# A change to a kernel

A Trainium2 kernel in raw Bass. Each change is traced through the code before it is run; then its result is given, and at the end why.

## The inputs

From the reference program:

~~~python
D_MODEL = 1024
BATCH = 1
SEQ = 1024
DEPTH = 1
D_MIX = D_MODEL
D_LRU = D_MIX // 2
D_SGU = D_MIX - D_LRU
LRU_HEADS = 8
LRU_HEAD_DIM = D_LRU // LRU_HEADS
CONV_WIDTH = 4
LRU_C = 8.0
SGU_HEADS = 8
SGU_HEAD_DIM = D_SGU // SGU_HEADS
CHUNK = 128
N_EXPERTS = 32
TOP_K = 4
D_EXPERT = D_MODEL
SWIGLU_ALPHA = 1.702
SWIGLU_LIMIT = 7.0
EXPERT_BLOCK = 128
EPS = 1e-6
kernel_name = 'hymba_style_rglru_sgu_moe_adaln_layer'
_drawn_inputs = setup_inputs
def setup_inputs(seed: int = 0) -> dict:
    key = jax.random.key(seed)
    ks = jax.random.split(key, 32)
    f32 = jnp.float32
    L = DEPTH
    def nrm(k, shape, scale):
        return jax.random.normal(k, shape, f32) * scale
    def gain(k, shape):
        return 1.0 + 0.1 * jax.random.normal(k, shape, f32)
    a0 = jax.random.uniform(ks[12], (L, D_LRU), f32, 0.9, 0.999)
    a_base = a0 ** (1.0 / LRU_C)
    lru_lambda = jnp.log(a_base) - jnp.log1p(-a_base)
    return {
        'x': nrm(ks[0], (BATCH, SEQ, D_MODEL), 1.0),
        'c': nrm(ks[1], (BATCH, D_MODEL), 1.0),
        'ada_w': nrm(ks[2], (L, D_MODEL, 6 * D_MODEL), 0.5 * D_MODEL ** -0.5),
        'ada_b': nrm(ks[3], (L, 6 * D_MODEL), 0.02),
        'norm1_g': gain(ks[4], (L, D_MODEL)),
        'w_in': nrm(ks[5], (L, D_MODEL, 2 * D_MIX), D_MODEL ** -0.5),
        'conv_w': nrm(ks[6], (L, CONV_WIDTH, D_LRU), CONV_WIDTH ** -0.5),
        'conv_b': nrm(ks[7], (L, D_LRU), 0.02),
        'lru_wr': nrm(ks[8], (L, LRU_HEADS, LRU_HEAD_DIM, LRU_HEAD_DIM), LRU_HEAD_DIM ** -0.5),
        'lru_br': nrm(ks[9], (L, D_LRU), 0.1),
        'lru_wi': nrm(ks[10], (L, LRU_HEADS, LRU_HEAD_DIM, LRU_HEAD_DIM), LRU_HEAD_DIM ** -0.5),
        'lru_bi': nrm(ks[11], (L, D_LRU), 0.1),
        'lru_lambda': lru_lambda,
        'sgu_ln_g': gain(ks[13], (L, D_SGU)),
        'sgu_ln_b': nrm(ks[14], (L, D_SGU), 0.02),
        'sgu_w': nrm(ks[15], (L, SGU_HEADS, CHUNK, CHUNK), 0.5 * CHUNK ** -0.5),
        'sgu_b': 1.0 + nrm(ks[16], (L, SGU_HEADS, CHUNK), 0.1),
        'gnorm_lru_g': gain(ks[17], (L, D_LRU)),
        'gnorm_sgu_g': gain(ks[18], (L, D_SGU)),
        'w_out': nrm(ks[19], (L, D_MIX, D_MODEL), D_MIX ** -0.5),
        'norm2_g': gain(ks[20], (L, D_MODEL)),
        'router_w': nrm(ks[21], (L, D_MODEL, N_EXPERTS), D_MODEL ** -0.5),
        'router_b': nrm(ks[22], (L, N_EXPERTS), 0.01),
        'exp_w_gu': nrm(ks[23], (L, N_EXPERTS, D_MODEL, 2 * D_EXPERT), D_MODEL ** -0.5),
        'exp_b_gu': nrm(ks[24], (L, N_EXPERTS, 2 * D_EXPERT), 0.02),
        'exp_w_down': nrm(ks[25], (L, N_EXPERTS, D_EXPERT, D_MODEL), D_EXPERT ** -0.5),
        'exp_b_down': nrm(ks[26], (L, N_EXPERTS, D_MODEL), 0.02),
        'final_g': gain(ks[27], (D_MODEL,)),
    }
def setup_inputs(seed=0):
    import zlib
    import numpy as np
    out = dict(_drawn_inputs(seed))
    spreads = {}
    factors = {'conv_b': 2.976,
     'lru_br': 7.272,
     'lru_bi': 4.824,
     'sgu_ln_g': 5.187,
     'sgu_ln_b': 50.203,
     'router_b': 4.954,
     'exp_b_gu': 8.0,
     'exp_b_down': 8.0,
     'sgu_b': 3.448}
    for name, (base, spread) in spreads.items():
        noise = np.random.default_rng([zlib.crc32(name.encode()), seed]).standard_normal(out[name].shape)
        drawn = base * np.exp(spread * noise) if base else spread * noise
        out[name] = __import__('jax').numpy.asarray(drawn.astype(out[name].dtype))
    for name, factor in factors.items():
        out[name] = (out[name] * factor).astype(out[name].dtype)
    return out
~~~

## The kernel

This version passes the check below. Parts that the changes do not touch are left out, as marked.

~~~python
from contextlib import ExitStack
import concourse.bass as bass
from concourse import mybir
F32 = mybir.dt.float32
BF16 = mybir.dt.bfloat16
I32 = mybir.dt.int32
ACT = mybir.ActivationFunctionType
ALU = mybir.AluOpType
AX = mybir.AxisListType
P = 128
D = 1024
S = 1024
KT = D // P
TT = S // P
BANK = 512
DL = 512
CT = DL // P
NE = 32
TOPK = 4
SLOTS = 128
NB = S // SLOTS
UNIT = 32
UMAX = SLOTS // UNIT
MAX_ITEMS = NE + S * TOPK // SLOTS
MAX_UNITS = NE + S * TOPK // UNIT
ROUND = float(2 ** 23)
# ... lines 27 to 30 left out
TRASH = SLOTS
SEMW = 16
# ... lines 33 to 40 left out
SH1, SC1, G1, SH2, SC2, G2 = (8 * i for i in range(6))
DENSE = [("ada", 0), ("ada", 1), ("ada", 2), ("ada", 3), ("win", 0), ("ada", 4), ("ada", 5), ("win", 1),
         ("ada", 6), ("ada", 7), ("win", 2), ("ada", 8), ("ada", 9), ("win", 3), ("ada", 10), ("ada", 11),
         ("wout", 0), ("wout", 1)]
DENSE_AT = {key: n for n, key in enumerate(DENSE)}
# ... lines 46 to 53 stand in the diff
TURNED_AFTER = {3: (0, 1, 2), 4: (3,), 5: (4,), 6: (5,), 7: (7,)}
def bank_jobs():
    jobs = [("cols", 0, "dve")]
    jobs += [("mod", j, "dve") for j in range(4)]
    jobs += [("zT", (k, th), "dve" if k % 2 else "act") for th in range(2) for k in range(KT)]
    jobs += [("xa", (m, th), "dve") for m in range(CT) for th in range(2)]
    jobs += [("g1row", q, "dve") for q in range(2)]
# ... lines 61 to 106 left out
BANKS = 8
# ... lines 108 to 115 left out
def build(nc, ins, out):
    x, c, ada_w, ada_b = ins["x"][0], ins["c"], ins["ada_w"][0], ins["ada_b"]
    w_in, w_out = ins["w_in"][0], ins["w_out"][0]
    w_gu, w_down = ins["exp_w_gu"][0], ins["exp_w_down"][0]
# ... lines 120 to 123 left out
    with ExitStack() as ctx:
        def sb(name, shape, dt=F32):
            return ctx.enter_context(nc.sbuf_tensor(name, shape, dt))
        def sem(name):
            return ctx.enter_context(nc.semaphore(name))
        big = sb("big", [P, 6, 4096])
        r1 = sb("r1", [P, 8192])
        r2 = sb("r2", [P, 16384])
        psum = ctx.enter_context(nc.psum_tensor("psum", [P, BANKS, BANK], F32))
# ... lines 133 to 150 left out
        router_s = s5[:, 2560:2816].rearrange("p (k e) -> p k e", k=KT)
        shift_w = s5[:, 2816:3072].rearrange("p (k e) -> p k e", k=KT)
        shift_sum = s5[:, 3072:3104]
        lgT_sb = s5[:, 3104:3360].rearrange("p (h n) -> p h n", h=2)
        zT = r1[:, :].rearrange("p (k n) -> p k n", k=KT)
# ... lines 156 to 163 left out
        z2T = r2[:, 4096:8192].rearrange("p (k n) -> p k n", k=KT)
        z_quarters = r2[:, 0:1024].rearrange("p (u n) -> p u n", u=UMAX)
        z_blocks = r2[:, 1024:2048].rearrange("p (u k n) -> p u k n", u=UMAX, k=KT)
        izT = r2[:, 2048:3072].rearrange("p (k n) -> p k n", k=KT)
        actT = r2[:, 3072:4096].rearrange("p (u k n) -> p u k n", u=UMAX, k=KT)
# ... lines 169 to 173 left out
        y_sb = r2[:, 6656:7680].rearrange("p (u n) -> p u n", u=UMAX)
        bias_rows = r2[:, 8192:8192 + 2 * BIAS]
        onehot = r2[:, 9728:10240].bitcast(BF16).rearrange("p (t n) -> p t n", t=TT)
        repeat = r2[:, 10240:10496].bitcast(BF16).rearrange("p (u i n) -> p u i n", u=UMAX, i=4)
        quarter_of = r2[:, 11008:11008 + LISTS * UMAX].bitcast(I32)
        gate_of = r2[:, 11392:11392 + LISTS * UMAX]
        iota_s = r2[:, 12288:13312]
        gate_tab = r2[:, 13312:14080].bitcast(BF16).rearrange("p (e t i) -> p e t i", e=NE, t=TT)
        consts_b = s5[:, 3840:4096].bitcast(BF16)
        rt = r2[:, 14592:16384]
        rank = rt[:, 1088:1344].rearrange("p (t e) -> p t e", t=TT)
# ... lines 185 to 191 stand in the diff
        prow = r2[:, 0:P]
        cols = sb("cols", [P, NROWS])
        cact = sb("cact", [P, KT])
        mod = sb("mod", [P, 48])
        scale1 = sb("scale1", [P, KT])
        affine2 = sb("affine2", [P, 2, KT])
        scale2 = affine2[:, 0, :]
        gacc = sb("gacc", [P, 2, 512])
        g1row = sb("g1row", [P, D])
# ... lines 201 to 208 left out
        bn2 = sb("bn2", [P, TT, 2])
        rb_rows = sb("rb_rows", [P, NE])
        g2_rows = sb("g2_rows", [P, 256])
        first6 = sb("first6", [P, TT, 6], BF16)
        ident_b = sb("ident_b", [P, TABLE], BF16)
# ... lines 214 to 220 stand in the diff
        slot_quarter = sb("slot_quarter", [P, 2, UMAX])
        quarter = sb("quarter", [P, 1])
        shift2 = sb("shift2", [P, 2, KT])
        cur6 = g1row[:, 384:408].bitcast(BF16).rearrange("p (t i) -> p t i", t=TT)
        lst_b = g1row[:, 408:411].bitcast(BF16)
        rows6 = g1row[:, 416:440].rearrange("p (u i) -> p u i", i=6)
        row_t = g1row[:, 440:452].rearrange("p (a u) -> p a u", a=3)
        gate_cur = g1row[:, 452:456]
        gather_idx = sb("gather_idx", [P, UMAX], I32)
        scatter_idx = sb("scatter_idx", [P, UMAX], I32)
# ... lines 231 to 273 left out
        bias_in = sem("bias_in")
# ... lines 275 to 280 left out
        items_filled = sem("items_filled")
        first_in = [sem(f"first_in{u}") for u in range(UMAX)]
        first_blocked = sem("first_blocked")
        first_made = [sem(f"first_made{c}") for c in range(2)]
        exp_made = sem("exp_made")
        top_made = sem("top_made")
# ... lines 287 to 292 stand in the diff
        hot_made = sem("hot_made")
        list_made = sem("list_made")
        list_read = sem("list_read")
        idx_made = sem("idx_made")
        rows_in = sem("rows_in")
# ... lines 298 to 320 left out
        fing_in = sem("fing_in")
        fin_sum = sem("fin_sum")
        fin_root = sem("fin_root")
        fin_rstd = sem("fin_rstd")
        fin_scaled = sem("fin_scaled")
# ... lines 326 to 332 stand in the diff
            with eng.If_lt(units, u + 1):
                eng.nop()
            with eng.Else():
                body()
                eng.nop()
        def bank_of(n):
            return psum[:, n % BANKS, :]
        def wait_drained(eng, n):
            who, count = drained_by(n)
            eng.wait_ge(act_drained if who == "act" else dve_drained, count)
        LAST_ACT = sum(j[2] == "act" for j in JOBS)
        LAST_DVE = sum(j[2] == "dve" for j in JOBS)
        def gu_slab(k):
            at = (k % 2) * 2048
            return big[:, SLOT_OF_PAIR[k // 2], at:at + 2048]
        def down_slab(f):
            at = (f % 4) * D
            return big[:, SLOT_OF_PAIR[4 + f // 4], at:at + D]
        def chunk_tile(q):
            if q < 8:
                return gu_slab(q)
            at = (q % 2) * 2048
# ... lines 355 to 362 stand in the diff
            for name, rows in PARAM_ROWS:
                src = ins[name]
                pat = {2: "a (r p) -> (a r) p", 3: "a w (r p) -> (a w r) p"}[len(src.shape)]
                sp_.dma_start(prow[ROW[name]:ROW[name] + rows, :], src.rearrange(pat, p=P)).then_inc(param_in, SEMW)
            for n, (kind, j) in enumerate(DENSE):
                if n == DENSE_SLOTS:
                    for t in range(TT):
                        sp_.dma_start(x_rows[:, t, :], x[t * P:(t + 1) * P, :]).then_inc(x_in[t], SEMW)
                if n >= DENSE_SLOTS:
                    old, i = DENSE[n - DENSE_SLOTS]
                    if old == "ada":
                        sp_.wait_ge(gemv_made, i + 1)
                    else:
                        last = ("v", TT - 1) if i == 3 else (("xa", "ya", "u")[i], (CT - 1, 1))
                        sp_.wait_ge(filled, JOB[last] + 1)
                w = {"ada": ada_w, "win": w_in, "wout": w_out}[kind]
                sp_.dma_start(ring((kind, j)), w[:, j * 512:(j + 1) * 512].rearrange("(k p) n -> p k n", p=P)
                              ).then_inc(dense_in[n % DENSE_SLOTS], SEMW)
            sp_.wait_ge(filled, JOB[("v", TT - 1)] + 1)
            for t in range(TT):
# ... lines 383 to 397 stand in the diff
                    sp_.wait_ge(gemv_made, 12)
                if q == 4:
                    sp_.wait_ge(filled, JOB[("ssq", (1, 1))] + 1)
                if q == 6:
                    sp_.wait_ge(filled, JOB[("wo", (TT - 1, 1))] + 1)
                    sp_.wait_ge(hs_out, SEMW * (2 + TT))
# ... lines 404 to 427 stand in the diff
                          ).then_inc(fing_in, SEMW)
            units = sp_.value_load(items_i[0:1, CUM_UNITS + NE - 1:CUM_UNITS + NE], min_val=NE, max_val=MAX_UNITS)
            sp_.wait_ge(acc_out, units * SEMW + SEMW * TT)
            for t in range(TT):
                sp_.dma_start(h_rows[:, t, :], acc_rows[t * P:(t + 1) * P, :]).then_inc(fin_in[t], SEMW)
            for t in range(TT):
                sp_.wait_ge(fin_made, t + 1)
                sp_.dma_start(out_rows[t * P:(t + 1) * P, :], h_rows[:, t, :]).then_inc(stored, SEMW)
            sp_.wait_ge(stored, SEMW * TT)
        @block.gpsimd
        def _(pool):
            chain = [0]
            def link(ins_):
                chain[0] += 1
                ins_.then_inc(pool_chain, 1)
                pool.wait_ge(pool_chain, chain[0])
            link(pool.memset(ident[:, :], 0.0))
            link(pool.affine_select(out=ident[:, :], in_=ident[:, :], compare_op=ALU.not_equal, fill=1.0, base=0,
# ... lines 446 to 448 left out
            link(pool.affine_select(out=before[:, :], in_=before[:, :], compare_op=ALU.is_gt, fill=0.0, base=0,
                                    pattern=[[1, P]], channel_multiplier=-1))
            link(pool.tensor_copy(before_b, before[:, :]))
            link(pool.tensor_copy(ones_b, ones[:, :]))
            link(pool.tensor_copy(ident_b[:, :], ident[:, 0:TABLE]))
# ... lines 454 to 456 left out
            link(pool.iota(iota_e[:, :], pattern=[[1, NE]], base=0, channel_multiplier=0,
                           allow_small_or_imprecise_dtypes=True))
            link(pool.iota(pidx[:, :], pattern=[[0, 1]], base=0, channel_multiplier=1,
# ... lines 460 to 475 left out
            pool.dma_start(wm_raw, ins["sgu_w"][0].rearrange("h t s -> t h s")).then_inc(wm_in, SEMW)
            for s in range(2):
                for bd, w in ((wr_bd, "lru_wr"), (wi_bd, "lru_wi")):
                    pool.dma_start(bd[64 * s:64 * s + 64, :, 64 * s:64 * s + 64],
                                   ins[w][0].rearrange("(c s) i o -> s i c o", s=2)[s]).then_inc(mixpar_in, SEMW)
# ... lines 481 to 483 left out
            for dst, src in ((ln_g, "sgu_ln_g"), (ln_b, "sgu_ln_b")):
                pool.dma_start(dst, ins[src].broadcast_to([P, DL])).then_inc(mixpar_in, SEMW)
            pool.dma_start(router_w, ins["router_w"][0].rearrange("(k p) e -> p k e", p=P)).then_inc(mixpar_in, SEMW)
            pool.wait_ge(const_made, 1)
            for rows in (hs_rows, acc_rows):
                pool.dma_start(rows[S:S + P, :].rearrange("p (a n) -> p a n", a=4),
                               zero[:, :].unsqueeze(1).broadcast_to([P, 4, 256])).then_inc(hs_out, SEMW)
            pool.wait_ge(filled, JOB[("zT", (KT - 1, 1))] + 1)
            pool.dma_start(g1row[:, :], ins["ada_b"][0:1, 2 * D:3 * D].broadcast_to([P, D])).then_inc(rowpar_in, SEMW)
            pool.dma_start(rb_rows[:, :], ins["router_b"].broadcast_to([P, NE])).then_inc(rowpar_in, SEMW)
# ... lines 494 to 510 left out
            pool.dma_start(shift2[:, :, :], shift_rows.rearrange("a (p k) -> p a k", k=KT)).then_inc(shift2_made, SEMW)
# ... lines 512 to 536 left out
            def gather(turn, step):
                pool.wait_ge(idx_made, turn + 1)
                pool.wait_ge(z_blocked, turn)
# ... lines 540 to 561 left out
            pool.wait_ge(items_ready, 1)
# ... lines 563 to 587 left out
            pool.wait_ge(rows_in, (total + 1) * (UMAX * SEMW))
        @block.scalar
        def _(act):
            chain = [0]
            def link(ins_):
                chain[0] += 1
                ins_.then_inc(act_chain, 1)
                act.wait_ge(act_chain, chain[0])
# ... lines 596 to 685 left out
            def turned(t):
# ... lines 687 to 689 left out
                at = (t % 4) * P
# ... lines 691 to 702 left out
            def modulate(turn, half):
                act.wait_ge(z_blocked, turn + 1)
# ... lines 705 to 718 left out
            act.wait_ge(first_blocked, 1)
# ... lines 720 to 723 left out
            for half in range(2):
                modulate_first(half, 1, UMAX).then_inc(z_made[half], 1)
            act.wait_ge(items_ready, 1)
# ... lines 727 to 752 left out
        def _(pe):
# ... lines 754 to 761 left out
            def mod_cols(j):
                b = open_bank("mod", j)
                pe.wait_ge(gemv_made, j + 1)
                for i in range(4):
                    last = pe.matmul(b[:, i:i + 1], gacc[:, j % 2, i * P:(i + 1) * P], ones[:, 0:1],
                                     start=(i == 0), stop=True, skip_group_check=True)
                last.then_inc(filled, 1)
# ... lines 769 to 772 left out
            def gate_2_row(q):
                b = open_bank("g2row", q)
                pe.wait_ge(gemv_made, 10 + q + 1)
                for i in range(2):
                    at = 32 * (2 * q + i)
                    last = pe.matmul(b[at:at + 32, 0:256], ones[:, 0:UNIT], gacc[:, q, 256 * i:256 * i + 256],
                                     start=True, stop=True, skip_group_check=True)
                last.then_inc(filled, 1)
            def project(name, key, m, th):
                b = open_bank(name, (m, th))
                w = ring(key)
                for k in range(KT):
                    last = pe.matmul(b, w[:, k, m * P:(m + 1) * P], zT[:, k, th * 512:(th + 1) * 512],
                                     start=(k == 0), stop=(k == KT - 1))
                last.then_inc(filled, 1)
# ... lines 788 to 790 left out
            pe.transpose(b[:, 0:NROWS], prow[0:NROWS, :], ident[0:NROWS, 0:NROWS]).then_inc(filled, 1)
            for j in range(4):
                mod_cols(j)
            for th in range(2):
                pe.wait_ge(x_scaled, 4 * th + 4)
                for k in range(KT):
                    b = open_bank("zT", (k, th))
                    for i in range(4):
                        last = pe.transpose(b[:, i * P:(i + 1) * P], x_rows[:, 4 * th + i, k * P:(k + 1) * P], ident[:, :])
                    last.then_inc(filled, 1)
            dense_ready(("win", 0))
            for who, drained in (("act", act_drained), ("dve", dve_drained)):
                pe.wait_ge(drained, drained_before(JOB[("zT", (KT - 1, 1))], who))
# ... lines 804 to 809 left out
            for q in range(2):
                b = open_bank("wm", q)
                for i in range(4):
                    last = pe.transpose(b[:, i * P:(i + 1) * P], wm_raw[:, 4 * q + i, :], ident[:, :])
                last.then_inc(filled, 1)
# ... lines 815 to 821 left out
            def sum_squares(grp, th):
                b = open_bank("ssq", (grp, th))
                if (grp, th) == (1, 0):
                    pe.wait_ge(squares, 2 * grp + th + 1)
                    for ct in range(CT):
                        last = pe.matmul(b, ones[:, :], lru_t[:, ct, th * 512:(th + 1) * 512],
                                         start=(ct == 0), stop=(ct == CT - 1))
                    last.then_inc(filled, 1)
# ... lines 830 to 854 left out
            def mix(t):
                pe.wait_ge(v_affine, t + 1)
                b = open_bank("mix", t)
                for hp in range(4):
                    for s in range(2):
                        h = 2 * hp + s
                        last = pe.matmul(b[64 * s:64 * s + 64, hp * P:(hp + 1) * P], v_rows[:, t, h * 64:(h + 1) * 64],
                                         wmT[:, h, :], start=(hp == 0), stop=True, skip_group_check=True)
                last.then_inc(filled, 1)
            for t in range(TT):
                b = open_bank("v", t)
                for k in range(KT):
                    last = pe.matmul(b, zT[:, k, t * P:(t + 1) * P], ring(("win", 3))[:, k, :],
                                     start=(k == 0), stop=(k == KT - 1))
                last.then_inc(filled, 1)
# ... lines 870 to 878 left out
            def turn_half(t, half):
                b = open_bank("z2T", (t, half))
                for k in range(4 * half, 4 * half + 4):
                    at = (k % 4) * P
                    last = pe.transpose(b[:, at:at + P], h_rows[:, t, k * P:(k + 1) * P], ident[:, :])
                last.then_inc(filled, 1)
# ... lines 885 to 888 left out
            def logits(th):
                b = open_bank("lgT", th)
                for half in range(2):
                    wait_drained(pe, JOB[("z2T", (4 * th + 3, half))])
                    for k in range(4 * half, 4 * half + 4):
                        for j in range(4):
                            last = pe.matmul(b[32 * j:32 * j + 32, 0:P], router_s[:, k, :], z2T[:, k, j * P:(j + 1) * P],
                                             start=(k == 0), stop=(k == KT - 1), skip_group_check=True)
                last.then_inc(filled, 1)
            def logits_by_token(th):
                b = open_bank("lg", th)
                wait_drained(pe, JOB[("lgT", th)])
                pe.transpose(b[:, 0:P], lgT_sb[:, th, :], ident[:, :]).then_inc(filled, 1)
            def rank_part(th):
                b = bank_of(JOB[("rank", 0)])
                for t in range(TT + 1):
                    for u in range(4 * th, min(t, 4 * th + 3) + 1):
                        last = pe.matmul(b[:, t * NE:(t + 1) * NE], before_b if u == t else ones_b, sel_b[:, u, :],
                                         start=(t == 0 and u == 0), stop=(u == min(t, TT - 1)), skip_group_check=True)
                return last
            for t in range(TT):
                for dh in range(2):
# ... lines 911 to 915 left out
                    for ct in range(2 * CT):
                        src = yaT if ct < CT else uT
                        last = pe.matmul(b, src[:, ct % CT, t * P:(t + 1) * P], ring(("wout", dh))[:, ct, :],
                                         start=(ct == 0), stop=(ct == 2 * CT - 1))
                    last.then_inc(filled, 1)
# ... lines 921 to 931 left out
                if t == 1:
                    b = open_bank("lbias", 0)
                    pe.wait_ge(shift_summed, 1)
                    pe.matmul(b[:, 0:NE], ones[:, :], shift_sum, start=True, stop=True).then_inc(filled, 1)
# ... lines 936 to 952 left out
            def make_list(n, release=None):
# ... lines 954 to 956 left out
                for t in range(TT):
                    values = first6[:, t, :] if isinstance(n, int) and n == 1 else cur6[:, t, :]
                    last = pe.matmul(psum[:, 6, 0:6], onehot[:, t, :], values,
                                     start=(t == 0), stop=(t == TT - 1), skip_group_check=True)
                    if t == 0 and release is not None:
                        last.then_inc(release, 1)
                last.then_inc(list_made, 1)
            def repeat_rows(n, release=None):
# ... lines 965 to 967 left out
                for u in range(UMAX):
                    ins_ = pe.matmul(psum[:, 7, 6 * u:6 * u + 6], repeat[:, u, :, :].rearrange("p i n -> p (i n)"),
                                     lst_b, start=(u == 0), stop=True, skip_group_check=True)
                    if u == 0 and release is not None:
                        ins_.then_inc(release, 1)
                ins_.then_inc(rows_repeated, 1)
# ... lines 974 to 989 stand in the diff
                pe.wait_ge(sem_, level)
            def gate_and_linear(u, half, release=None, first=False, between=None):
                for k in range(4 * half, 4 * half + 4):
                    if u == 0:
                        pe.wait_ge(w_arrived[k], SEMW if first else arrived)
                    rhs = gu_slab(k).rearrange("p (a n) -> p a n", a=2)
                    for j in range(4):
                        last = pe.matmul(psum[32 * j:32 * j + 32, u, :].rearrange("p (a n) -> p a n", a=2),
                                         izT[:, k, u * UNIT:(u + 1) * UNIT], rhs[:, :, 256 * j:256 * j + 256],
                                         start=(k == 0), stop=(k == KT - 1), skip_group_check=True)
                        if release is not None and k == 4 * half and j == 0:
                            last.then_inc(release, 1)
                    if between is not None:
                        between(k % 4)
                if half == 1:
                    last.then_inc(gu_made, 1)
            def down(u):
                for f in range(KT):
# ... lines 1008 to 1011 left out
                    if u == 0 and f % 2 == 0:
                        pe.wait_ge(w_arrived[8 + f // 2], arrived)
                    for i in range(4):
                        ins_ = pe.matmul(psum[32 * i:32 * i + 32, 4 + u % 2, 0:256],
                                         actT[:, u, f, :], down_slab(f)[:, 256 * i:256 * i + 256],
                                         start=(f == 0), stop=(f == KT - 1), skip_group_check=True)
                ins_.then_inc(dn_made, 1)
# ... lines 1019 to 1048 stand in the diff
                gate_and_linear(1, 0)
            def first_1b():
                gate_and_linear(1, 1)
            def first_2a():
                gate_and_linear(2, 0)
            def first_2b():
                gate_and_linear(2, 1)
            def first_3a():
                gate_and_linear(3, 0)
            def first_3b():
                gate_and_linear(3, 1)
# ... lines 1060 to 1072 left out
            last_item = pe.snap(total - 1)
            def gate_and_linear_of(g):
                pe.wait_ge(z_made[0], g + 1)
                gate_and_linear(0, 0)
                def first_3():
                    gate_and_linear(3, 0)
                def first_2():
                    gate_and_linear(2, 0)
# ... lines 1081 to 1115 left out
        def _(dve):
            chain = [0]
            def link(ins_):
                chain[0] += 1
                ins_.then_inc(dve_chain, 1)
                dve.wait_ge(dve_chain, chain[0])
# ... lines 1122 to 1262 left out
            def normalise_v(half):
# ... lines 1264 to 1272 left out
                for t in range(4 * half, 4 * half + 4):
                    dve.tensor_scalar(v_rows[:, t, :], v_rows[:, t, :], bn2[:, t, 0:1], rstd[:, t:t + 1],
                                      ALU.subtract, ALU.mult).then_inc(v_normed, 1)
            def gate_sgu(half):
                for t in range(4 * half, 4 * half + 4):
                    b = take("mix", t)
                    tmp = gacc[:, t % 2, :].rearrange("p (h t) -> p h t", h=4)
# ... lines 1280 to 1283 left out
                    dve.tensor_tensor(u, u, tmp, ALU.mult).then_inc(sgu_made, 1)
# ... lines 1285 to 1302 left out
            dve.tensor_reduce(shift_sum, shift_w.rearrange("p k e -> p e k"), AX.X, ALU.add).then_inc(shift_summed, 1)
# ... lines 1304 to 1313 left out
            def turned(t):
                b = take("z2T", (t, 1))
                at = (t % 4) * P
                dve.tensor_copy(z2T[:, 4:8, at:at + P], b.rearrange("p (k n) -> p k n", k=4)).then_inc(dve_drained, 1)
# ... lines 1318 to 1320 left out
            def select(th):
# ... lines 1322 to 1324 left out
                dve.tensor_tensor(lg36[:, tiles, 0:NE], b[:, 0:P].rearrange("p (t e) -> p t e", t=4),
                                  rstd[:, tiles].unsqueeze(2).broadcast_to([P, 4, NE]), ALU.mult).then_inc(dve_drained, 1)
# ... lines 1327 to 1339 left out
            for t in range(TT):
# ... lines 1341 to 1351 left out
                if t == 1:
                    b = take("lbias", 0)
                    dve.tensor_tensor(rb_rows[:, :], b[:, 0:NE], rb_rows[:, :], ALU.add).then_inc(dve_drained, 1)
# ... lines 1355 to 1369 left out
            before_of = b[:, 0:TT * NE].rearrange("p (t e) -> p t e", t=TT)
# ... lines 1371 to 1375 left out
            dve.tensor_tensor(onehot, iota_s[:, 0:SLOTS].unsqueeze(1).broadcast_to([P, TT, SLOTS]),
                              rank[:, :, 0:1].broadcast_to([P, TT, SLOTS]), ALU.is_equal).then_inc(hot_made, 1)
            link(dve.tensor_copy(run_off[:, :], b[:, TT * NE:(TT + 1) * NE]))
            link(dve.scalar_tensor_tensor(out=rank[:, :, 1:NE], in0=before_of[:, :, 1:NE], scalar=1.0,
                                          in1=sel_b[:, :, 1:NE], op0=ALU.add, op1=ALU.mult))
            def read_list(n):
                dve.wait_ge(list_made, n)
                dve.tensor_copy(lst_b, psum[:, 6, 0:6]).then_inc(list_read, 1)
            def rows_here(n, step):
                dve.wait_ge(rows_repeated, n)
                step(dve.tensor_copy(rows6, psum[:, 7, 0:6 * UMAX].rearrange("p (u i) -> p u i", i=6)))
                dve.sem_inc(rows_taken, 1)
            def make_idx(turn, step):
                step(dve.scalar_tensor_tensor(out=row_t[:, 0, :], in0=rows6[:, :, 0], scalar=float(4 * P),
# ... lines 1390 to 1392 left out
                dve.scalar_tensor_tensor(out=quarter_of[:, bass.ds(turn * UMAX, UMAX)], in0=row_t[:, 0, :],
                                         scalar=quarter[:, 0:1], in1=row_t[:, 1, :], op0=ALU.add, op1=ALU.add
                                         ).then_inc(idx_made, 1)
            def make_gates(turn, step):
                step(dve.tensor_tensor(row_t[:, 2, :], rows6[:, :, 4], rows6[:, :, 5], ALU.add))
                step(dve.tensor_tensor(gate_of[:, bass.ds(turn * UMAX, UMAX)], rows6[:, :, 3], row_t[:, 2, :], ALU.add))
            read_list(1)
            rows_here(1, link)
            make_idx(0, link)
# ... lines 1402 to 1429 stand in the diff
            link(dve.tensor_reduce(items_e, tmp, AX.X, ALU.add))
            link(dve.tensor_tensor(item_b, pidx[:, 0:1], items_b, ALU.subtract))
            link(dve.tensor_scalar(item_b, item_b, float(NB - 1), 0.0, ALU.min, ALU.max))
            link(dve.scalar_tensor_tensor(out=spare, in0=items_e, scalar=float(UMAX), in1=units_e,
                                          op0=ALU.mult, op1=ALU.subtract))
            link(dve.tensor_tensor(over, spare, items_e, ALU.subtract))
            link(dve.scalar_tensor_tensor(out=over, in0=over, scalar=0.0, in1=item_b, op0=ALU.max, op1=ALU.min))
            link(dve.tensor_tensor(less, spare, item_b, ALU.min))
            link(dve.tensor_tensor(less, less, over, ALU.add))
            link(dve.scalar_tensor_tensor(out=item_s, in0=item_b, scalar=float(UMAX), in1=less,
                                          op0=ALU.mult, op1=ALU.subtract))
            link(dve.tensor_scalar(item_s, item_s, float((NB - 1) * UMAX), 0.0, ALU.min, ALU.max))
# ... lines 1442 to 1444 left out
            link(dve.tensor_tensor(less, spare, item_b, ALU.is_gt))
            link(dve.tensor_tensor(next_b, spare, next_b, ALU.is_gt))
            link(dve.tensor_tensor(last_b, spare, last_b, ALU.is_gt))
            link(dve.tensor_tensor(less, less, next_b, ALU.add))
# ... lines 1449 to 1463 stand in the diff
                                       [:, bass.ds(e * (TT * 6), TT * 6)].rearrange("p (t i) -> p t i", t=TT))
            def make_onehot(turn):
                start = item_value(dve, IT_START, turn, 0, (NB - 1) * UMAX)
                e = item_value(dve, IT_E, turn, 0, NE - 1)
                slots = iota_s[:, bass.ds(start * UNIT, SLOTS)]
                ranks = rank.rearrange("p t e -> p (t e)")[:, bass.DynSlice(e, TT, step=NE)]
                current(e)
                dve.tensor_tensor(onehot, slots.unsqueeze(1).broadcast_to([P, TT, SLOTS]),
                                  ranks.unsqueeze(2).broadcast_to([P, TT, SLOTS]), ALU.is_equal).then_inc(hot_made, 1)
            def block_rows(turn):
                dve.wait_ge(rows_in, turn * (UMAX * SEMW))
                dve.wait_ge(z_made[0], turn)
                dve.wait_ge(z_made[1], turn)
                dve.transpose(z_blocks, z_quarters.rearrange("p u (n k) -> p u k n", k=KT)
# ... lines 1478 to 1494 left out
            with dve.Fori(0, total) as g:
                count_ = [0]
                def step(ins_):
                    count_[0] += 1
                    ins_.then_inc(dve_chain, 1)
# ... lines 1500 to 1507 stand in the diff
                    gate_u, lin_u = gate_sb[:, u % 2, :], lin_sb[:, u % 2, :]
                    dve.wait_ge(gu_made, prior + (u + 1))
                    dve.tensor_tensor(gate_u, psum[:, u, 0:256], bias_rows[:, bass.ds(bias_at, 256)], ALU.add
                                      ).then_inc(gate_biased, 1)
                    dve.scalar_tensor_tensor(out=lin_u, in0=psum[:, u, 256:512], scalar=1.0,
                                             in1=bias_rows[:, bass.ds(bias_at + 256, 256)], op0=ALU.add, op1=ALU.add
# ... lines 1514 to 1524 left out
                    dve.transpose(actT[:, u, :, :], act_sb[:, u % 2, :].rearrange("p (n k) -> p k n", k=KT)).then_inc(at_made, 1)
                def result(u):
                    dve.wait_ge(dn_made, prior + (u + 1))
                    dve.tensor_tensor(y_sb[:, u, :], psum[:, 4 + u % 2, 0:256],
                                      bias_rows[:, bass.ds(bias_at + 512, 256)], ALU.add).then_inc(dn_drained, 1)
# ... lines 1530 to 1536 stand in the diff
                def activate_2():
                    activate(2)
                    by_units(dve, units, 3, activate_3)
                def activate_1():
                    activate(1)
# ... lines 1542 to 1547 left out
                step(dve.tensor_copy(gate_cur, gate_of[:, bass.ds(g * UMAX, UMAX)]))
# ... lines 1549 to 1567 left out
_INS = ['x', 'c', 'ada_w', 'ada_b', 'norm1_g', 'w_in', 'conv_w', 'conv_b', 'lru_wr', 'lru_br', 'lru_wi', 'lru_bi',
        'lru_lambda', 'sgu_ln_g', 'sgu_ln_b', 'sgu_w', 'sgu_b', 'gnorm_lru_g', 'gnorm_sgu_g', 'w_out', 'norm2_g',
        'router_w', 'router_b', 'exp_w_gu', 'exp_b_gu', 'exp_w_down', 'exp_b_down', 'final_g']
def kernel(**inputs):
# ... lines 1572 to 1576 left out
    arrays, ins = {}, {}
    for name in _INS:
        a = _np.ascontiguousarray(inputs[name])
        arrays[f"in_{name}_dram"] = a
        ins[name] = nc.dram_tensor(f"in_{name}_dram", a.shape, _mybir.dt.from_np(a.dtype), kind="ExternalInput").ap()
# ... lines 1582 to 1585 left out
~~~

## The check

Each version is built for the chip and then run in the instruction-level simulator with its race detector on. The run must end, and the outputs must be finite and agree with the reference within bounds. A version can fail by a data race, a semaphore race, a deadlock, NaN or inf, wrong values, a read of memory that it has not written, or a refusal by the build. The simulator fills memory that was never written with NaN and refuses most reads of bytes that still belong to an earlier tile.

## Change 1, to the kernel above

~~~diff
--- before.py
+++ after.py
@@ -46,8 +46,11 @@
 DENSE_SLOTS = 4
 CHUNKS = 12
 SLOT_OF_PAIR = (2, 3, 4, 0, 1, 5)
-IT_E, IT_START, IT_UNITS, IT_BEFORE = range(4)
-CUM_ITEMS, CUM_UNITS = 4 * P, 4 * P + NE
+WORDS = 5
+IT_E, IT_START, IT_UNITS, IT_BEFORE, IT_PLACE = range(WORDS)
+WORD = 96
+CUM_ITEMS, CUM_UNITS, EXPERT_AT = WORDS * WORD, WORDS * WORD + NE, WORDS * WORD + 2 * NE
+KEY = 64.0
 TABLE = MAX_ITEMS + 8
 BIAS = 768
 LISTS = MAX_ITEMS + 3
@@ -185,7 +188,7 @@
         before_b = consts_b[:, 0:P]
         ones_b = consts_b[:, P:2 * P]
         sel_b = consts_b[:, 2 * P:2 * P + TT * NE].rearrange("p (t e) -> p t e", t=TT)
-        items_i = rt[0:1, 0:CUM_UNITS + NE].bitcast(I32)
+        items_i = rt[0:1, 0:EXPERT_AT + NE].bitcast(I32)
         ident = sb("ident", [P, P])
         ones = sb("ones", [P, P])
         before = lru_t[:, 0, 0:P]
@@ -214,7 +217,10 @@
         run_off = g1row[:, 0:32]
         it_f = g1row[:, 32:352].rearrange("p (i e) -> p i e", i=10)
         it_c = g1row[:, 352:368]
-        it_b = g1row[:, 368:370].bitcast(BF16)
+        it_b = g1row[:, 368:371].bitcast(BF16)
+        it_p = g1row[:, 460:468]
+        placed = g1row[:, 472:504].bitcast(BF16)
+        at_place = g1row[:, 512:576]
         pidx = sb("pidx", [P, 1])
         iota_e = sb("iota_e", [P, NE])
         tokpart = sb("tokpart", [P, TT, 3])
@@ -287,6 +293,8 @@
         sel_made = sem("sel_made")
         rsum_made = sem("rsum_made")
         gates_made = sem("gates_made")
+        places_made = sem("places_made")
+        places_filled = sem("places_filled")
         item_f_made = sem("item_f_made")
         items_ready = sem("items_ready")
         w_arrived = [sem(f"w_arrived{q}") for q in range(CHUNKS)]
@@ -326,7 +334,7 @@
         fin_made = sem("fin_made")
         stored = sem("stored")
         def item_value(eng, what, g, low, high):
-            return eng.value_load(items_i[0:1, bass.ds(g + what * P, 1)], min_val=low, max_val=high)
+            return eng.value_load(items_i[0:1, bass.ds(g + what * WORD, 1)], min_val=low, max_val=high)
         def item_count(eng):
             return eng.value_load(items_i[0:1, CUM_ITEMS + NE - 1:CUM_ITEMS + NE], min_val=NE, max_val=MAX_ITEMS)
         def by_units(eng, units, u, body):
@@ -355,8 +363,8 @@
             return big[:, SLOT_OF_PAIR[q // 2], at:at + 2048].rearrange("p (k n) -> p k n", k=2)
         def chunk_source(e, q):
             if q < 8:
-                return w_gu[e].rearrange("(p k) n -> k p n", k=KT)[q]
-            return w_down[e].rearrange("(p k) n -> p k n", k=KT)[:, 2 * (q - 8):2 * (q - 8) + 2, :]
+                return w_gu[bass.ds(e, 1)].rearrange("o (p k) n -> k (o p) n", k=KT)[q]
+            return w_down[bass.ds(e, 1)].rearrange("o (p k) n -> (o p) k n", k=KT)[:, 2 * (q - 8):2 * (q - 8) + 2, :]
         block = ctx.enter_context(nc.Block())
         @block.sync
         def _(sp_):
@@ -383,15 +391,15 @@
                 sp_.dma_start(h_rows[:, t, :], x[t * P:(t + 1) * P, :]).then_inc(xr_in[t], SEMW)
             def load_chunk(e, q):
                 sp_.dma_start(chunk_tile(q), chunk_source(e, q)).then_inc(w_arrived[q], SEMW)
-            def bias_in_rows(e):
-                at = (e % 2) * BIAS
+            def bias_in_rows(e, place):
+                at = (place % 2) * BIAS
                 for j in range(4):
                     rows = bias_rows[32 * j:32 * j + 32, at:at + BIAS]
                     sp_.dma_start(rows[:, 0:512].rearrange("p (a n) -> p a n", a=2),
-                                  ins["exp_b_gu"][0, e:e + 1, :].rearrange("o (a n) -> o a n", a=2)
+                                  ins["exp_b_gu"][0, bass.ds(e, 1), :].rearrange("o (a n) -> o a n", a=2)
                                   [:, :, 256 * j:256 * j + 256].broadcast_to([UNIT, 2, 256])).then_inc(bias_in, SEMW)
                     sp_.dma_start(rows[:, 512:768],
-                                  ins["exp_b_down"][0, e:e + 1, 256 * j:256 * j + 256].broadcast_to([UNIT, 256])
+                                  ins["exp_b_down"][0, bass.ds(e, 1), 256 * j:256 * j + 256].broadcast_to([UNIT, 256])
                                   ).then_inc(bias_in, SEMW)
             for q in range(CHUNKS):
                 if q == 0:
@@ -404,24 +412,26 @@
                 if q == 8:
                     for u in range(UMAX):
                         sp_.wait_ge(first_in[u], SEMW)
-                    bias_in_rows(0)
+                    bias_in_rows(0, 0)
                 if q == 10:
                     sp_.wait_ge(gates_made, 1)
+                    sp_.wait_ge(places_filled, 1)
                 load_chunk(0, q)
             sp_.wait_ge(items_ready, 1)
-            for e in range(1, NE):
-                done = sp_.value_load(items_i[0:1, CUM_ITEMS + e - 1:CUM_ITEMS + e], min_val=1, max_val=MAX_ITEMS)
+            for place in range(1, NE):
+                e = sp_.value_load(items_i[0:1, EXPERT_AT + place:EXPERT_AT + place + 1], min_val=0, max_val=NE - 1)
+                done = sp_.value_load(items_i[0:1, CUM_ITEMS + place - 1:CUM_ITEMS + place], min_val=1, max_val=MAX_ITEMS)
                 for q in range(CHUNKS):
                     if q % 4 == 0:
                         sp_.wait_ge(freed[q // 4], done)
                     load_chunk(e, q)
                     if q == 3:
-                        sp_.wait_ge(bias_in, SEMW * 8 * e)
-                        if e >= 2:
-                            used = sp_.value_load(items_i[0:1, CUM_UNITS + e - 2:CUM_UNITS + e - 1],
+                        sp_.wait_ge(bias_in, SEMW * 8 * place)
+                        if place >= 2:
+                            used = sp_.value_load(items_i[0:1, CUM_UNITS + place - 2:CUM_UNITS + place - 1],
                                                   min_val=1, max_val=MAX_UNITS)
                             sp_.wait_ge(dn_drained, used)
-                        bias_in_rows(e)
+                        bias_in_rows(e, place)
             total = item_count(sp_)
             sp_.wait_ge(freed[1], total)
             sp_.dma_start(final_g, ins["final_g"].rearrange("(a n) -> a n", a=1).broadcast_to([P, D])
@@ -974,16 +984,16 @@
             loaded = [pe.alloc_register(f"loaded{i}") for i in range(3)]
             units = pe.alloc_register("units")
             before_ = pe.alloc_register("before_")
-            expert = pe.alloc_register("expert")
+            place = pe.alloc_register("place")
             arrived = pe.alloc_register("arrived")
             level = pe.alloc_register("level")
             def load_word(turn, i):
-                pe.reg_load(loaded[i], items_i[0:1, bass.ds(turn + (IT_E, IT_UNITS, IT_BEFORE)[i] * P, 1)])
+                pe.reg_load(loaded[i], items_i[0:1, bass.ds(turn + (IT_PLACE, IT_UNITS, IT_BEFORE)[i] * WORD, 1)])
             def begin_item():
-                pe.reg_alu(expert, loaded[0], 0, ALU.max)
+                pe.reg_alu(place, loaded[0], 0, ALU.max)
                 pe.reg_alu(units, loaded[1], 1, ALU.max)
                 pe.reg_alu(before_, loaded[2], 0, ALU.max)
-                pe.reg_mul(arrived, expert, SEMW)
+                pe.reg_mul(arrived, place, SEMW)
                 pe.reg_add(arrived, arrived, SEMW)
             def wait_unit(sem_, n):
                 pe.reg_add(level, before_, n)
@@ -1019,30 +1029,26 @@
             make_list(1)
             pe.wait_ge(tables_made, 1)
             repeat_rows(1)
-            def make_items(k):
-                if k == 1:
-                    pe.wait_ge(item_f_made, 1)
-                    for i in range(4):
-                        last = pe.matmul(psum[0:1, 5, i * P:i * P + TABLE], it_b[:, i:i + 1], ident_b[:, 0:TABLE],
-                                         start=(i == 0), stop=True, skip_group_check=True)
-                    last.then_inc(items_filled, 1)
-            def load_first(k):
-                if k == 0:
-                    pe.wait_ge(items_ready, 1)
-                    load_word(0, 0)
-                if k == 1:
-                    load_word(0, 1)
-                    load_word(0, 2)
-                if k == 2:
-                    begin_item()
-                    load_word(1, 0)
-                if k == 3:
-                    load_word(1, 1)
-                    load_word(1, 2)
+            def make_places():
+                pe.wait_ge(places_made, 1)
+                pe.matmul(psum[:, 5, 0:2 * NE], ones_b[0:NE, :], placed[0:NE, :], start=True, stop=True,
+                          skip_group_check=True).then_inc(places_filled, 1)
+            def make_items():
+                pe.wait_ge(item_f_made, 1)
+                for i in range(WORDS):
+                    last = pe.matmul(psum[0:1, 5, i * WORD:i * WORD + TABLE], it_b[:, i:i + 1], ident_b[:, 0:TABLE],
+                                     start=(i == 0), stop=True, skip_group_check=True)
+                last.then_inc(items_filled, 1)
             pe.wait_ge(first_made[0], 1)
-            gate_and_linear(0, 0, first=True, between=make_items)
+            gate_and_linear(0, 0, first=True, between=lambda k: make_places() if k == 0 else None)
             pe.wait_ge(first_made[1], 1)
-            gate_and_linear(0, 1, first=True, between=load_first)
+            gate_and_linear(0, 1, first=True, between=lambda k: make_items() if k == 2 else None)
+            pe.wait_ge(items_ready, 1)
+            for i in range(3):
+                load_word(0, i)
+            begin_item()
+            for i in range(3):
+                load_word(1, i)
             for half in range(2):
                 pe.wait_ge(z_made[half], 1)
             def first_1a():
@@ -1402,28 +1408,50 @@
             def block_first(u):
                 dve.wait_ge(first_in[u], SEMW)
                 return dve.transpose(z_blocks[:, u, :, :], z_quarters[:, u, :].rearrange("p (n k) -> p k n", k=KT))
-            count, nitem, cum, mask, tmp, zero_e, nunit, cumu, own = (it_f[:, i, :] for i in range(9))
+            key, nitem, cum, mask, tmp, zero_e, nunit, cumu, own, spot = (it_f[:, i, :] for i in range(10))
             (item_e, item_s, item_u, item_j, items_b, units_b, units_e, items_e, item_b, spare, over, next_b, last_b,
-             less) = (it_c[:, i:i + 1] for i in range(14))
+             less) = (it_c[:, i:i + 1] for i in (0, 1, 2, 3, 5, 6, 7, 8, 9, 10, 11, 12, 13, 14))
+            item_p = it_c[:, 4:5]
+            units_p, key_p, less_p, low_p, place_p = (it_p[:, i:i + 1] for i in range(5))
             dve.wait_ge(exp_made, 2)
             link(dve.tensor_reduce(rsum, ex4, AX.X, ALU.add))
             dve.reciprocal(rsum, rsum).then_inc(rsum_made, 1)
             link(dve.memset(zero_e, 0.0))
-            for number, size in ((nitem, SLOTS), (nunit, UNIT)):
-                link(dve.tensor_scalar(number, run_off[:, :], 1.0 / size, 0.5 - 0.25 / size, ALU.mult, ALU.add))
+            def at_least_one(number, count, size):
+                link(dve.tensor_scalar(number, count, 1.0 / size, 0.5 - 0.25 / size, ALU.mult, ALU.add))
                 link(dve.tensor_scalar(number, number, ROUND, None, ALU.add))
                 link(dve.tensor_scalar(number, number, -ROUND, 1.0, ALU.add, ALU.max))
+            at_least_one(nunit, run_off[:, :], UNIT)
+            link(dve.scalar_tensor_tensor(out=key, in0=nunit, scalar=KEY, in1=iota_e[:, :], op0=ALU.mult, op1=ALU.subtract))
+            link(dve.memset(key[:, 0:1], KEY * KEY * KEY))
+            link(dve.tensor_tensor(tmp, key, ident[:, 0:NE], ALU.mult))
+            link(dve.tensor_reduce(key_p, tmp, AX.X, ALU.add))
+            link(dve.tensor_tensor(tmp, nunit, ident[:, 0:NE], ALU.mult))
+            link(dve.tensor_reduce(units_p, tmp, AX.X, ALU.add))
+            link(dve.tensor_scalar(mask, key, key_p, None, ALU.is_gt))
+            link(dve.tensor_reduce(less_p, mask, AX.X, ALU.add))
+            link(dve.tensor_scalar(low_p, less_p, -2.0, float(2 * NE - 1), ALU.mult, ALU.add))
+            link(dve.scalar_tensor_tensor(out=place_p, in0=less_p, scalar=2.0, in1=low_p, op0=ALU.mult, op1=ALU.min))
+            link(dve.tensor_scalar(spot, iota_e[:, :], place_p, None, ALU.is_equal))
+            dve.tensor_scalar(placed[:, 0:NE], spot, units_p, None, ALU.mult)
+            dve.tensor_scalar(placed[:, NE:2 * NE], spot, pidx[:, 0:1], None, ALU.mult).then_inc(places_made, 1)
+            block_first(0).then_inc(first_blocked, 1)
+            dve.wait_ge(places_filled, 1)
+            link(dve.tensor_copy(at_place, psum[:, 5, 0:2 * NE]))
+            nunit = at_place[:, 0:NE]
+            at_least_one(nitem, nunit, UMAX)
             link(dve.tensor_tensor_scan(cum, nitem, zero_e, 0.0, ALU.add, ALU.add))
             link(dve.tensor_tensor_scan(cumu, nunit, zero_e, 0.0, ALU.add, ALU.add))
             link(dve.tensor_scalar(mask, cum, pidx[:, 0:1], None, ALU.is_le))
-            link(dve.tensor_reduce(item_e, mask, AX.X, ALU.add))
-            link(dve.tensor_scalar(item_e, item_e, float(NE - 1), None, ALU.min))
-            block_first(0).then_inc(first_blocked, 1)
+            link(dve.tensor_reduce(item_p, mask, AX.X, ALU.add))
+            link(dve.tensor_scalar(item_p, item_p, float(NE - 1), None, ALU.min))
             link(dve.tensor_tensor(tmp, mask, nitem, ALU.mult))
             link(dve.tensor_reduce(items_b, tmp, AX.X, ALU.add))
             link(dve.tensor_tensor(tmp, mask, nunit, ALU.mult))
             link(dve.tensor_reduce(units_b, tmp, AX.X, ALU.add))
-            link(dve.tensor_scalar(own, iota_e[:, :], item_e, None, ALU.is_equal))
+            link(dve.tensor_scalar(own, iota_e[:, :], item_p, None, ALU.is_equal))
+            link(dve.tensor_tensor(tmp, own, at_place[:, NE:2 * NE], ALU.mult))
+            link(dve.tensor_reduce(item_e, tmp, AX.X, ALU.add))
             link(dve.tensor_tensor(tmp, own, nunit, ALU.mult))
             link(dve.tensor_reduce(units_e, tmp, AX.X, ALU.add))
             link(dve.tensor_tensor(tmp, own, nitem, ALU.mult))
@@ -1449,15 +1477,17 @@
             link(dve.tensor_tensor(less, less, last_b, ALU.add))
             link(dve.tensor_scalar(item_u, less, -1.0, float(UMAX), ALU.mult, ALU.add))
             link(dve.tensor_scalar(item_u, item_u, 1.0, float(UMAX), ALU.max, ALU.min))
-            dve.tensor_copy(it_b, it_c[:, 0:4]).then_inc(item_f_made, 1)
+            dve.tensor_copy(it_b[:, 0:WORDS], it_c[:, 0:WORDS]).then_inc(item_f_made, 1)
             for u in range(1, UMAX):
                 ins_ = block_first(u)
             ins_.then_inc(z_blocked, 1)
             dve.wait_ge(items_filled, 1)
             link(dve.tensor_copy(items_i[0:1, CUM_ITEMS:CUM_ITEMS + NE], cum[0:1, :]))
             link(dve.tensor_copy(items_i[0:1, CUM_UNITS:CUM_UNITS + NE], cumu[0:1, :]))
-            dve.tensor_copy(items_i[0:1, 0:4 * P].rearrange("o (i g) -> o i g", i=4)[:, :, 0:TABLE],
-                            psum[0:1, 5, 0:4 * P].rearrange("o (i g) -> o i g", i=4)[:, :, 0:TABLE]).then_inc(items_ready, 1)
+            link(dve.tensor_copy(items_i[0:1, EXPERT_AT:EXPERT_AT + NE], at_place[0:1, NE:2 * NE]))
+            dve.tensor_copy(items_i[0:1, 0:WORDS * WORD].rearrange("o (i g) -> o i g", i=WORDS)[:, :, 0:TABLE],
+                            psum[0:1, 5, 0:WORDS * WORD].rearrange("o (i g) -> o i g", i=WORDS)[:, :, 0:TABLE]
+                            ).then_inc(items_ready, 1)
             dve.wait_ge(items_ready, 1)
             def current(e):
                 return dve.tensor_copy(cur6[:, :, :], gate_tab.rearrange("p e t i -> p (e t i)")
@@ -1500,8 +1530,8 @@
                     dve.wait_ge(dve_chain, g * STEPS + (base + count_[0]))
                 units = dve.to_reg(item_value(dve, IT_UNITS, g, 1, UMAX))
                 prior = item_value(dve, IT_BEFORE, g, 0, MAX_UNITS)
-                e = item_value(dve, IT_E, g, 0, NE - 1)
-                bias_at = dve.snap((e % 2) * BIAS)
+                place = item_value(dve, IT_PLACE, g, 0, NE - 1)
+                bias_at = dve.snap((place % 2) * BIAS)
                 block_rows(g + 1)
                 make_onehot(g + 3)
                 def activate(u):
@@ -1530,7 +1560,7 @@
                     dve.wait_ge(dn_drained, prior + (u + 1))
                     dve.scalar_tensor_tensor(out=y_sb[:, u, :], in0=y_sb[:, u, :], scalar=gate_cur[:, u:u + 1],
                                              in1=g2_rows[:, :], op0=ALU.mult, op1=ALU.mult).then_inc(y_made, 1)
-                dve.wait_ge(bias_in, e * (8 * SEMW) + 8 * SEMW)
+                dve.wait_ge(bias_in, place * (8 * SEMW) + 8 * SEMW)
                 activate(0)
                 def activate_3():
                     activate(3)
~~~

### Trace

1. Hunks in order.
   - Constants: `WORDS = 5`, `IT_PLACE`, `WORD = 96`, `EXPERT_AT`, `KEY`.
   - `items_i` extent.
   - `it_b` widens to 368:371. New views of `g1row`: `it_p` 460:468, `placed` 472:504 (bf16), `at_place` 512:576.
   - Semaphores `places_made` and `places_filled`.
   - `item_value` stride; `chunk_source` and bias rows indexed by a runtime `e`.
   - SP: extra wait at q == 10, then a loop over places.
   - PE: `place` replaces `expert`; `make_places` and `make_items` write bank 5; the first loads move.
   - DVE: sort of experts, matmul round trip, item table by place, five words copied, bias parity by place.

2. Table extents. `MAX_ITEMS` = 32 + 4096/128 = 64, so `TABLE` = 72, which fits in `WORD` = 96. CUM_ITEMS = 480, CUM_UNITS = 512, EXPERT_AT = 544, end 576. The old end was 512 + 32 + 32 = 576, so `items_i` keeps its extent in `rt`, below `rank` at 1088. The printed `make_onehot(g + 3)` reads at most word 66, below 72. The unwritten gaps 72..95 of each word are not reached. This closes.

3. Views of `g1row`. The printed neighbours are `it_c` 352:368, `it_b` 368:371, `cur6` 384:408, `lst_b` 408:411, `rows6` 416:440, `row_t` 440:452 and `gate_cur` 452:456. The new ranges start at 460, 472 and 512 and end by 576 of 1024. `placed` has 32 words, which are 64 bf16 columns, as `[:, NE:2 * NE]` needs. `it_f` has ten rows, and the tenth is now `spot`. `it_c` has 16 columns: the names take (0..3, 5..14), 14 indices for 14 names, and `item_p` takes 4. None overlap in the printed lines. Lines 201 to 208 are left out, so a further view there cannot be excluded.

4. Is the order of experts a permutation? `key` = 64 * units - e. Units reach 32 and e reaches 31, so keys are distinct and at least 33. Expert 0 is forced to 64^3 = 262144 against at most 2048, so its rank is 0. On partition p < 32, `key_p` is key[p] through `ident[:, 0:NE]`, and `less_p` is its rank r. `place_p` = min(2r, 63 - 2r): r = 0 gives 0, r = 1 gives 2, r = 15 gives 30, r = 16 gives min(32, 31) = 31, r = 31 gives 1. All 32 places are met once. On partitions from 32 up, `key_p` is 0, r is 32 and place is min(64, -1) = -1, so `spot` is zero there. Expert 0 stays first, which `load_chunk(0, q)`, `bias_in_rows(0, 0)` and the first `onehot`, made from `rank[:, :, 0:1]`, assume.

5. The matmul round trip. `pe.matmul(psum[:, 5, 0:2 * NE], ones_b[0:NE, :], placed[0:NE, :]` has K = 32, M = 128, N = 64, both operands bf16 starting at partition 0. Units up to 32 and ids up to 31 are exact in bf16. The result reaches all 128 partitions, so `at_place` is defined wherever the item table is computed.
   `places_made` is on the second of two adjacent writes of `placed`. The Trainium skill's VectorE page says the next op does not start until the pipe has emptied, with the warning that this is no visibility fence. Does the first write escape the semaphore? It lies before an instruction that completes after it on a strict FIFO queue, and PE waits for the later completion. The warning concerns reads with no semaphore between; here there is one. Closed.

6. Does `nitem` keep its value? It is now ceil(units / 4) through n/4 + 0.5 - 0.0625: n = 1 gives 0.6875 and rounds to 1, n = 4 gives 1.4375 and 1, n = 5 gives 1.6875 and 2, n = 7 gives 2.1875 and 2. Ceil of ceil(count/32)/4 equals ceil(count/128). `nunit` is rebound to `at_place[:, 0:NE]` before `cum`, `cumu`, `units_b` and `units_e`, so every sum runs in place order. `item_e` selects the id through `own`, and `make_onehot` still indexes `rank` and `gate_tab` by `IT_E`. Every read of a fresh value here follows a `link`.

7. Bank 5. `make_places` overwrites columns 0:64 with start=True. DVE copies them with a `link`, and only then reaches `item_f_made`, for which `make_items` waits. `make_items` writes at 0, 96, 192, 288 and 384, ending at 456 of 512, with start only at i = 0. The skill's PSUM page says such a start clears the bits of the whole bank on the quadrants written, so the old set bits of columns 0:64 go too, and i = 1..4 overwrite. The final copy reads 72 columns per word, all written.
   Could an earlier job in bank 5 still be undrained when `make_places` runs earlier than `make_items` used to? DVE has waited `exp_made` 2 and read the rank bank before `places_made`. The moved point has only item arithmetic and `block_first` after it on DVE, so it gives up no printed drain. `down(1)` returns to bank 5 only after PE's `items_ready` wait.

8. Deadlock? DVE: `places_made`, `block_first(0)` with `first_blocked`, then wait `places_filled`. ACT waits `first_blocked` before its first modulation. PE waits `first_made[0]`, does k = 0 on `w_arrived[0]`, then `make_places`. Every increment precedes the wait that might close a cycle. `make_items` at k = 6 waits `item_f_made`, which needs only `places_filled`. `items_filled` then lets DVE raise `items_ready`, for which PE waits before `load_word`. ACT's lines between `first_blocked` and the second modulation are left out, but `z_blocked` needs no PE work beyond `places_filled`. No cycle.

9. Is `ones_b` overwritten under `make_places`? It lies in s5 at 3840:4096. Chunks 10 and 11 use slot 5 by `SLOT_OF_PAIR`, chunk 11 covering 2048:4096. SP has `sp_.wait_ge(places_filled, 1)` at q == 10, before both. `places_filled` needs chunk 0 and the gathered first rows, not chunks 10 or 11. Closed. `ident` and `ident_b` are tensors of their own.

10. SP loop. place = 1: `e` from EXPERT_AT + 1, `done` = cum[0], `freed` waited to `done`. At q == 3, `bias_in` >= 128 is exactly the first place's 8 * 16. place = 2: `used` = cumu[0], parity 0 again, so unit results of place 0 are drained before its rows are overwritten. place = 31: wait 3968, `used` = cumu[29]. DVE waits place * 128 + 128 and reads at (place % 2) * BIAS; PE waits (place + 1) * 16 on each `w_arrived`. All three count by place.
    The EXPERT_AT copy is linked ahead of the instruction carrying `items_ready`, so SP reads written words.

11. Are the dynamic sources legal? `w_gu[bass.ds(e, 1)]` keeps an axis of one, and (o p) merges with o stride 1024 rows = 128 * 8 rows, a consistent stride. The last dim stays contiguous. The destination is a static SBUF tile. Shapes equal the old ones: [P, 2048] and [P, 2, 1024]. SP now has one more `value_load` per place. Register allocation is the builder's, and the Trainium skill does not say what its limit is; this stays a residual risk.

12. PE's first loads: three `load_word(0, i)`, `begin_item()`, three `load_word(1, i)`, all after `items_ready`. `begin_item` copies into other registers before the reload. `arrived` for place 0 is 16. No use of `expert` remains in printed lines.

13. Weighing. Values, order, bank reuse and counts all close. The riskiest new access is the read of `ones_b` and `placed` by `make_places` late in s5's life; `sp_.wait_ge(places_filled, 1)` closes it. What remains is unseen `g1row` views and the builder's handling of runtime DMA sources. The forecast is a pass.

Verdict before the run: it passes the check (chance of passing: 83 in 100).

### Result

The version passed the check. It also gave the right result on a Trainium2 chip.

## Why change 1 passed

A near version failed with a data race:

~~~text
RaceCondition: Single-core race (core 0)
WRITE(big) without proper synchronization with prior op READ(big) which is PE instruction #774, but this WRITE is only synchronized with PE instructions through #769. The current op is SDMA packets on HWDGE queue of SP (qSPDynamicHW) engines 0,1,2,3,4,5,6,7,8,9,10,11,12,13,14,15 (#64 on engine 0).
Prior Instruction I-6004 :  PE Matmult wait:S[places_made]>=1 out=[dt.float32@psum_set+2560:[[4096, 128], [1, 64]]] in=[dt.bfloat16@g1row_set+944:[[2048, 32], [1, 64]], dt.bfloat16@big_set+48768:[[49152, 32], [1, 128]]] start_tensor_calc=True stop_tensor_calc=True tile_size=(32, 128) tile_position=(0, 0)  update:S[places_filled]++1
[cut]
~~~

From that version to this one:

~~~diff
--- before.py
+++ after.py
@@ -416,4 +416,5 @@
                 if q == 10:
                     sp_.wait_ge(gates_made, 1)
+                    sp_.wait_ge(places_filled, 1)
                 load_chunk(0, q)
             sp_.wait_ge(items_ready, 1)
~~~

The place most easily broken is the late read of `ones_b`. `make_places` multiplies by `ones_b[0:NE, :]` during the first item, while SP is filling `big` with weights, in the end the same region too. `ones_b` is `consts_b[:, P:2 * P]`, words 3904:3968 of s5. `chunk_tile(11)` takes slot 5, words 2048:4096, so it covers them; chunk 10 takes 0:2048.

The added `sp_.wait_ge(places_filled, 1)` at `q == 10` stands before both loads. The increment sits on the matmul itself, and the Trainium skill's DMA page says a semaphore wait happens on the issuing sequencer before dispatch. SP therefore cannot issue chunk 11 until that read has completed.

Without the line, the near version still had `gates_made`, but its run found a write of `big` ordered with PE only through #769, against a read by #774. The prior instruction named is the matmul that waits for `places_made`, reading `big_set+48768`: 5 * 8192 + 7680 + 128 in bf16 elements, which is `ones_b`. The message does not name the chunk; likely it is 11, the only one covering those words.

The rule, that a DMA's write must wait for each compute engine's last read of the bytes it replaces, comes from the code and the message. In the earlier kernel the item step read `it_b` and `ident_b`, not `ones_b`; the last printed read of `ones_b` there is `rank_part`.

The trace in hindsight. The forecast was right. Step 9 decided it: it found the late read and closed it with the line whose absence made the near version race. One detail there is false: "It lies in s5 at 3840:4096". That is the range of `consts_b`; `ones_b` is 3904:3968, still inside chunk 11. The other numbers recount correctly.

Step 3 left unseen views of `g1row` open, step 8 rested partly on left-out ACT lines, step 11 left the register limit to the builder, and step 13 left it the runtime DMA sources. The pass shows that the build accepts them and that this run met no clash or hang. The chip run gave the right result as well.

To carry over. When a new matmul reads a constant kept in a buffer that a weight load later overwrites, find the load that covers those exact words and check that its issuer waits for that matmul's completion, since an older wait may cover only earlier reads.
